# Two-layer mixer trunk with dense feed-forward and mixture-of-experts layers

A Trainium2 kernel in Tile, and a series of changes to it. Each change is traced through the code, then its result is given.

The kernel keeps the residual `xT` in SBUF with features on the partitions and runs mixer, dense feed-forward, mixer and an eight-expert layer in turn. Most weights arrive by `nc.sync.dma_start` into `raw` tiles, and `split` turns each chunk into a rounded `hi` and a remainder `lo`, so that three TensorE matmuls replace one full-precision product in a PSUM bank. `Flow.step` prepares one chunk ahead of the matmuls, and after each chunk one closure is popped from `flow.queue`, which carries side work such as norm statistics, convolutions, the recurrence and attention heads. Slots and tracked tile dependencies order the engines, and the scheduler may move ready work ahead of blocked work. The expert layer gathers up to 128 tokens per expert with one-hot matmuls, adds weighted results into `self.acc`, and repeats under `tc.If(most > CAP)` for the overflow.

## The inputs

The reference program's inputs, by name, type and shape:

~~~text
x: float32 [1, 256, 1024]
norm_mix: float32 [2, 1024]
w_in: float32 [2, 1024, 7168]
conv_a_w: float32 [2, 3, 512]
wo_a: float32 [2, 512, 1024]
q_norm: float32 [2, 64]
k_norm: float32 [2, 64]
wo_b: float32 [2, 512, 1024]
conv_c_w: float32 [2, 4, 512]
conv_c_b: float32 [2, 512]
rg_w_r: float32 [2, 8, 64, 64]
rg_b_r: float32 [2, 512]
rg_w_i: float32 [2, 8, 64, 64]
rg_b_i: float32 [2, 512]
rg_lambda: float32 [2, 512]
wo_c: float32 [2, 512, 1024]
w_o: float32 [2, 1024, 1024]
norm_ffn: float32 [2, 1024]
ffn_w_gate: float32 [1, 1024, 2816]
ffn_w_up: float32 [1, 1024, 2816]
ffn_w_down: float32 [1, 2816, 1024]
moe_router: float32 [1, 1024, 8]
moe_w_gate: float32 [1, 8, 1024, 3584]
moe_w_up: float32 [1, 8, 1024, 3584]
moe_w_down: float32 [1, 8, 3584, 1024]
~~~

## The kernel

This version passes the check below.

~~~python
from collections import deque
import numpy as np
import concourse.bass as bass
import concourse.tile as tile
from concourse import mybir
from concourse._compat import with_exitstack
F32 = mybir.dt.float32
FR = mybir.dt.float32r
I32 = mybir.dt.int32
AF = mybir.ActivationFunctionType
OP = mybir.AluOpType
AX = mybir.AxisListType
PSUM = bass.MemoryType.PSUM
P = 128
D = 1024
KT = 8
S = 256
L = 2
NH = 8
NE = 8
F1 = 2816
FT1 = F1 // P
F2 = 3584
NC2 = F2 // 512
EPS = 1e-6
CAP = 128
RAWS = 4
K_ID, K_SUT, K_IOTA, K_MASK = 0, 128, 256, 384
K_COS = 640
K_SIN = 896
K_HSEL = 1152
K_TRI = 1154
K_N = 1218
Q_NM = 0
Q_NF = 16
Q_CA = 32
Q_CC = 56
Q_CB = 88
Q_BR = 96
Q_BI = 104
Q_LAM = 112
Q_QK = 120
Q_RT = 128
Q_N = 192
SWAP = list(range(8, 16)) + list(range(8)) + list(range(16, 32))
XA, BA, CA, QQ, KK, VV, XC, GC, GATE = range(9)
def _b(ap, pos, shape):
    return ap.unsqueeze(pos).to_broadcast(shape)
@with_exitstack
def trunk(ctx, tc, xt, cst, par, rgw, w_in, w_br, w_o, f_gu, f_d, m_g, m_u, m_d, out):
    nc = tc.nc
    dve, act, pe = nc.vector, nc.scalar, nc.tensor
    const = ctx.enter_context(tc.tile_pool(name="const", bufs=1))
    state = ctx.enter_context(tc.tile_pool(name="state", bufs=1))
    raws = ctx.enter_context(tc.tile_pool(name="raws", bufs=3))
    parts = ctx.enter_context(tc.tile_pool(name="parts", bufs=3))
    acts = ctx.enter_context(tc.tile_pool(name="acts", bufs=2))
    xT = state.tile([P, KT, S], F32, name="xT")
    par_t = const.tile([P, Q_N], F32, name="par_t")
    cst_t = const.tile([P, K_N], F32, name="cst_t")
    ones = const.tile([P, P], F32, name="ones")
    nc.gpsimd.memset(ones, 1.0)
    act.dma_start(par_t, par)
    for j in range(4):
        act.dma_start(xT[:, 2 * j:2 * j + 2], xt[:, 2 * j:2 * j + 2])
    act.dma_start(cst_t, cst)
    ident = cst_t[:, K_ID:K_ID + P]
    sut = cst_t[:, K_SUT:K_SUT + P]
    iota = cst_t[:, K_IOTA:K_IOTA + P]
    mask = cst_t[:, K_MASK:K_MASK + 256]
    cosT = cst_t[:, K_COS:K_COS + 256]
    sinT = cst_t[:, K_SIN:K_SIN + 256]
    hsel = cst_t[:, K_HSEL:K_HSEL + 2]
    tri = cst_t[:, K_TRI:K_TRI + 64].rearrange("p (a b) -> p a b", a=8)
    router = par_t[:, Q_RT:Q_RT + 64].rearrange("p (k e) -> p k e", k=KT)
    eps_t = const.tile([P, 1], F32, name="eps_t")
    dve.memset(eps_t, EPS)
    sp2 = const.tile([P, 8], F32, name="sp2")
    sp4 = const.tile([P, 8], F32, name="sp4")
    hb = const.tile([P, 16], F32, name="hb")
    def softplus_consts():
        lam = par_t[:, Q_LAM:Q_LAM + 8]
        dve.tensor_scalar(hb, par_t[:, Q_BR:Q_BR + 16], 0.5, None, OP.mult)
        t = [const.tile([P, 8], F32, name=f"spt{i}") for i in range(5)]
        a, e, s, q, w = t
        dve.tensor_scalar(a, lam, -1.0, None, OP.mult)
        dve.tensor_tensor(a, a, lam, OP.max)
        act.activation(e, a, AF.Exp, scale=-1.0)
        dve.tensor_scalar(s, e, 2.0, None, OP.add)
        dve.reciprocal(s, s)
        dve.tensor_tensor(s, s, e, OP.mult)
        dve.tensor_tensor(q, s, s, OP.mult)
        dve.memset(w, 1.0 / 15)
        for n in (13, 11, 9, 7, 5, 3, 1):
            dve.tensor_tensor(w, w, q, OP.mult)
            dve.tensor_scalar(w, w, 1.0 / n, None, OP.add)
        dve.tensor_tensor(w, w, s, OP.mult)
        dve.tensor_scalar(a, lam, -1.0, 0.0, OP.mult, OP.max)
        dve.tensor_scalar(w, w, 2.0, None, OP.mult)
        dve.tensor_tensor(w, w, a, OP.add)
        dve.tensor_scalar(sp2, w, -2.0, None, OP.mult)
        dve.tensor_scalar(sp4, w, -4.0, None, OP.mult)
    U = 1024
    def load(src, n, pieces=1):
        raw = raws.tile([P, 4096], F32, tag="raw", name="raw")
        step = n // pieces
        for i in range(pieces):
            nc.sync.dma_start(raw[:, i * step:(i + 1) * step], src[:, i * step:(i + 1) * step])
        return raw
    def split(raw, o, n):
        hi = parts.tile([P, U], FR, tag="whi", name="whi")
        lo = parts.tile([P, U], FR, tag="wlo", name="wlo")
        r = raw[:, o:o + n]
        act.copy(hi[:, :n], r)
        dve.tensor_tensor(lo[:, :n], r, hi[:, :n].bitcast(F32), OP.subtract)
        return hi, lo
    def mm3(ps, wh, wl, xh, xl, first, last):
        pe.matmul(ps, wh, xh, start=first, stop=False)
        pe.matmul(ps, wh, xl, start=False, stop=False)
        pe.matmul(ps, wl, xh, start=False, stop=last)
    def split_act(hi, lo, src, scale=None):
        if scale is None:
            act.copy(hi, src)
            dve.tensor_tensor(lo, src, hi.bitcast(F32), OP.subtract)
        else:
            act.activation(hi, src, AF.Copy, scale=scale)
            dve.scalar_tensor_tensor(lo, src, scale, hi.bitcast(F32), OP.mult, OP.subtract)
    psums = []
    def bank(tag, bufs, name):
        return psums[-1].tile([P, 512], F32, tag=tag, bufs=bufs, name=name)
    def bank2(tag, bufs, name):
        return bank(tag, bufs, name).rearrange("p (a b) -> p a b", a=2)
    class Flow:
        def __init__(self):
            self.next = None
            self.queue = deque()
        def push(self, *fs):
            self.queue.extend(fs)
        def flush(self, n=None):
            while self.queue and (n is None or n > 0):
                self.queue.popleft()()
                n = None if n is None else n - 1
        def until(self, mark):
            while mark not in done:
                self.queue.popleft()()
        def step(self, prep, mm, fill=1):
            cur, self.next = self.next, (prep(), mm, fill)
            if cur is not None:
                cur[1](cur[0])
                self.flush(cur[2])
        def end(self):
            cur, self.next = self.next, None
            if cur is not None:
                cur[1](cur[0])
                self.flush(cur[2])
    flow = Flow()
    done = set()
    def blocks(src, nk, xs, evac, pieces=1, fill=1):
        st = {}
        def prep(i):
            def f():
                if i == 0:
                    st["raw"] = load(src, nk * 512, pieces)
                return split(st["raw"], i * U, U)
            return f
        def mm(i):
            def f(w):
                xh, xl = xs()
                hi, lo = w
                n = U // (nk * P)
                for b in range(n):
                    blk_ = i * n + b
                    if blk_ % 2 == 0:
                        st["ps"] = bank2("mm", 4, "ps_mm")
                    for k in range(nk):
                        o = (b * nk + k) * P
                        mm3(st["ps"][:, blk_ % 2], hi[:, o:o + P], lo[:, o:o + P], xh[:, k], xl[:, k], k == 0, k == nk - 1)
                    if blk_ % 2 == 1:
                        evac(blk_ // 2, st["ps"])
            return f
        for i in range(nk * 512 // U):
            flow.step(prep(i), mm(i), fill)
    class Norm:
        def __init__(self, col):
            self.g = par_t[:, col:col + KT]
            self.xh = acts.tile([P, KT, S], FR, tag="hh", name="xgh")
            self.xl = acts.tile([P, KT, S], FR, tag="hl", name="xgl")
            self.ps = bank("sm", 3, "ps_st")
        def pair(self, j):
            for k in (2 * j, 2 * j + 1):
                split_act(self.xh[:, k], self.xl[:, k], xT[:, k], self.g[:, k:k + 1])
            sq = acts.tile([P, 2, S], F32, tag="sq", bufs=2, name="sq")
            act.activation(sq, xT[:, 2 * j:2 * j + 2], AF.Square)
            def sums():
                for b in range(2):
                    pe.matmul(self.ps[:, :S], ones, sq[:, b], start=j + b == 0, stop=j == 3 and b == 1)
            flow.push(sums)
        def finish(self):
            rstd = acts.tile([P, S], F32, tag="rstd", name="rstd")
            act.activation(rstd, self.ps[:, :S], AF.Sqrt, bias=eps_t, scale=1.0 / D)
            dve.reciprocal(rstd, rstd)
            self._rb = _b(rstd, 1, [P, 2, S])
            done.add(id(self))
        @property
        def rb(self):
            flow.until(id(self))
            return self._rb
        def raw_parts(self):
            return self.xh, self.xl
        def parts(self):
            return self.hh, self.hl
        def normed(self):
            def one(j):
                def f():
                    if j == 0:
                        self.hh = acts.tile([P, KT, S], FR, tag="hh", name="nh")
                        self.hl = acts.tile([P, KT, S], FR, tag="hl", name="nl")
                    t = acts.tile([P, 2, S], F32, tag="sq", bufs=2, name="xr")
                    dve.tensor_tensor(t, xT[:, 2 * j:2 * j + 2], self.rb, OP.mult)
                    for b in range(2):
                        k = 2 * j + b
                        split_act(self.hh[:, k], self.hl[:, k], t[:, b], self.g[:, k:k + 1])
                return f
            return [one(j) for j in range(4)]
    class Norms:
        def __init__(self, col):
            self.col = col
        def pair(self, j):
            if j == 0:
                self.norm = Norm(self.col)
            self.norm.pair(j)
            if j == 3:
                flow.push(self.norm.finish)
    def mixer(l, norm, mp):
        def t2(name, bufs=2, dt=F32):
            return mp.tile([P, 2, S], dt, tag=name, bufs=bufs, name=name)
        rg_t = mp.tile([P, 2, 4, P], F32, tag="rg", name="rg")
        act.dma_start(rg_t, rgw[l])
        xcp = mp.tile([P, 4, S + 3], F32, tag="xcp", name="xcp")
        nc.gpsimd.memset(xcp[:, :, 0:3], 0.0)
        xcv = [t2("xcv") for _ in range(2)]
        gl = [t2("gl") for _ in range(2)]
        ccw = par_t[:, Q_CC + 16 * l:Q_CC + 16 * l + 16].rearrange("p (k b) -> p k b", k=4)
        ccb = par_t[:, Q_CB + 4 * l:Q_CB + 4 * l + 4]
        def ev_xc(j, ps):
            dve.tensor_tensor(xcp[:, 2 * j:2 * j + 2, 3:S + 3], ps, norm.rb, OP.mult)
            def conv():
                for b in range(2):
                    f = 2 * j + b
                    o = xcv[j][:, b]
                    act.activation(o, xcp[:, f, 3:S + 3], AF.Identity, bias=ccb[:, f:f + 1], scale=ccw[:, 3, f:f + 1])
                    for k in range(3):
                        dve.scalar_tensor_tensor(o, xcp[:, f, k:k + S], ccw[:, k, f:f + 1], o, OP.mult, OP.add)
            flow.push(conv)
        def ev_gc(j, ps):
            g = gl[j]
            dve.tensor_tensor(g, ps, norm.rb, OP.mult)
            def gelu():
                w = t2("gw", 1)
                act.activation(w, g, AF.Square, scale=0.044715 ** 0.5)
                dve.scalar_tensor_tensor(w, w, 1.0, g, OP.add, OP.mult)
                act.activation(w, w, AF.Tanh, scale=0.7978845608028654)
                dve.scalar_tensor_tensor(g, w, 1.0, g, OP.add, OP.mult)
            flow.push(gelu)
        ch = mp.tile([P, 4, S], FR, tag="brh", bufs=2, name="ch")
        cl = mp.tile([P, 4, S], FR, tag="brl", bufs=2, name="cl")
        def recur(j):
            st = {}
            def gates():
                z = [bank2("sm", 3, "ps_z") for _ in range(2)]
                tr, ti = t2("l1", 1), t2("l2", 1)
                for i, t in ((0, tr), (1, ti)):
                    for b in range(2):
                        pe.matmul(z[i][:, b], rg_t[:, i, 2 * j + b], xcv[j][:, b], start=True, stop=True)
                    for b in range(2):
                        c = 8 * i + 4 * l + 2 * j + b
                        act.activation(t[:, b], z[i][:, b], AF.Tanh, bias=hb[:, c:c + 1], scale=0.5)
                st.update(tr=tr, ti=ti)
            def decay():
                tr, ti = st["tr"], st["ti"]
                a, w = t2("l3", 1), t2("l4", 1)
                for b in range(2):
                    f = 4 * l + 2 * j + b
                    act.activation(a[:, b], tr[:, b], AF.Exp, bias=sp4[:, f:f + 1], scale=sp4[:, f:f + 1])
                    act.activation(tr[:, b], tr[:, b], AF.Tanh, bias=sp2[:, f:f + 1], scale=sp2[:, f:f + 1])
                dve.scalar_tensor_tensor(w, a, 1.0, tr, OP.add, OP.mult)
                dve.tensor_scalar(w, w, 0.0, None, OP.min)
                dve.tensor_scalar(a, w, 1.0, None, OP.add)
                dve.scalar_tensor_tensor(w, a, 1.0, w, OP.add, OP.mult)
                dve.scalar_tensor_tensor(ti, ti, 1.0, xcv[j], OP.add, OP.mult)
                act.activation(w, w, AF.Sqrt, scale=-1.0)
                st.update(a=a, w=w)
            def scan():
                a, w, ti, tr = st["a"], st["w"], st["ti"], st["tr"]
                dve.tensor_tensor(ti, ti, w, OP.mult)
                for b in range(2):
                    dve.tensor_tensor_scan(tr[:, b], a[:, b], ti[:, b], 0.0, op0=OP.mult, op1=OP.add)
                dve.scalar_tensor_tensor(ti, gl[j], 0.25, tr, OP.mult, OP.mult)
                split_act(ch[:, 2 * j:2 * j + 2], cl[:, 2 * j:2 * j + 2], ti)
                if j == 1:
                    done.add(f"c{l}")
            return [gates, decay, scan]
        cv = {}
        qk = [[None] * 2 for _ in range(2)]
        ps_st = bank("at", 1, "ps_q")
        ps_s = ps_st[:, 0:32].rearrange("p (i t h) -> p i t h", i=2, t=2)
        def ev_qk(i):
            gain = par_t[:, Q_QK + 4 * l + 2 * i:Q_QK + 4 * l + 2 * i + 2]
            def ev(j, ps):
                sh = t2("sh", 1)
                sq = t2("sq2", 1)
                r = mp.tile([P, 2, S], F32, tag=f"qk{i}{j}", name=f"qk{i}{j}")
                act.activation(sq, ps, AF.Square)
                dve.stream_shuffle(sh, ps, SWAP)
                dve.scalar_tensor_tensor(r, ps, gain[:, 0:1], _b(cosT, 1, [P, 2, S]), OP.mult, OP.mult)
                def sums():
                    for b in range(2):
                        for tt in range(2):
                            f = 2 * j + b
                            pe.matmul(ps_s[:, i, tt, 2 * f:2 * f + 2], sq[:, b, tt * P:tt * P + P], hsel, start=True, stop=True)
                flow.push(sums)
                dve.scalar_tensor_tensor(sh, sh, gain[:, 1:2], _b(sinT, 1, [P, 2, S]), OP.mult, OP.mult)
                dve.tensor_tensor(r, r, sh, OP.add)
                qk[i][j] = r
            return ev
        rqk = mp.tile([P, 2, 2, 8], F32, tag="rqk", name="rqk")
        rq = rqk[:, 0]
        def qk_stats():
            act.activation(rqk, ps_s, AF.Sqrt, bias=eps_t)
            dve.reciprocal(rqk, rqk)
            kx = mp.tile([P, 2, 8, 64], F32, tag="xcp", name="kx")
            for t in range(2):
                act.copy(kx[:, t], _b(rqk[:, 1, t], 2, [P, 8, 64]))
            cv["kx"] = kx
        def k_scale(j):
            def f():
                pk = bank2("sm", 3, "ps_k")
                for b in range(2):
                    f_ = 2 * j + b
                    for t in range(2):
                        w = cv["kx"][:, t, 2 * f_:2 * f_ + 2].rearrange("p h d -> p (h d)")
                        pe.matmul(pk[:, b, t * P:t * P + P], w, ident, start=True, stop=True)
                dve.tensor_tensor(qk[1][j], qk[1][j], pk, OP.mult)
            return f
        v = mp.tile([P, 2, 512], F32, tag="v", name="v")
        def values():
            st = {}
            def prep(i):
                def f():
                    if i == 0:
                        st["raw"] = load(w_in[l, VV], 4096)
                        st["ps"] = [bank("mm", 4, "ps_v") for _ in range(2)]
                    return split(st["raw"], i * U, U)
                return f
            def mm(i):
                def f(w):
                    hi, lo = w
                    hh, hl = norm.parts()
                    for t in range(2):
                        ts = slice(t * P, t * P + P)
                        for k in (2 * i, 2 * i + 1):
                            o = (k % 2) * 512
                            pe.matmul(st["ps"][t], hh[:, k, ts], hi[:, o:o + 512], start=k == 0, stop=False)
                            pe.matmul(st["ps"][t], hh[:, k, ts], lo[:, o:o + 512], start=False, stop=False)
                            pe.matmul(st["ps"][t], hl[:, k, ts], hi[:, o:o + 512], start=False, stop=k == KT - 1)
                    if i == 3:
                        for t in range(2):
                            act.copy(v[:, t], st["ps"][t])
                return f
            for i in range(4):
                flow.step(prep(i), mm(i))
        def ev_xa(j, ps):
            if j == 0:
                cv["xa"] = [t2("xcv") for _ in range(2)]
                cv["ua"] = mp.tile([P, 4, S + 2], F32, tag="xcp", name="ua")
                nc.gpsimd.memset(cv["ua"][:, :, 0:2], 0.0)
                cv["ah"] = mp.tile([P, 4, S], FR, tag="brh", bufs=2, name="ah")
                cv["al"] = mp.tile([P, 4, S], FR, tag="brl", bufs=2, name="al")
            act.copy(cv["xa"][j], ps)
        caw = par_t[:, Q_CA + 12 * l:Q_CA + 12 * l + 12].rearrange("p (k b) -> p k b", k=3)
        def ev_ca(j, ps):
            ua, xa = cv["ua"], cv["xa"]
            dve.tensor_tensor(ua[:, 2 * j:2 * j + 2, 2:S + 2], xa[j], ps, OP.mult)
            for b in range(2):
                f = 2 * j + b
                o = xa[j][:, b]
                act.activation(o, ua[:, f, 2:S + 2], AF.Copy, scale=caw[:, 2, f:f + 1])
                for k in range(2):
                    dve.scalar_tensor_tensor(o, ua[:, f, k:k + S], caw[:, k, f:f + 1], o, OP.mult, OP.add)
        def ev_ba(j, ps):
            w = t2("gw", 1)
            dve.tensor_tensor(w, cv["xa"][j], ps, OP.mult)
            split_act(cv["ah"][:, 2 * j:2 * j + 2], cv["al"][:, 2 * j:2 * j + 2], w)
        bo = {}
        def head(h):
            f = h // 2
            pb = slice(64 * (h % 2), 64 * (h % 2) + 64)
            st = {}
            def scores():
                if h == 0:
                    bo["h"] = mp.tile([P, 4, S], FR, tag="brh", bufs=2, name="bh")
                    bo["l"] = mp.tile([P, 4, S], FR, tag="brl", bufs=2, name="bl")
                q, k = qk[0][f // 2][pb, f % 2], qk[1][f // 2][pb, f % 2]
                ps = bank("at", 1, "ps_s")
                pe.matmul(ps[:, 0:128], q[:, 0:128], k[:, 0:128], start=True, stop=True)
                pe.matmul(ps[:, 128:384], q[:, 128:256], k, start=True, stop=True)
                sm = mp.tile([P, 384], F32, tag="sm", bufs=2, name="sm")
                mx = mp.tile([P, 6], F32, tag="mx", bufs=4, name="mx")
                dve.tensor_tensor_reduce(sm[:, 0:128], ps[:, 0:128], mask[:, 128:256], rq[:, 0, h:h + 1], -3e38,
                                         OP.add, OP.max, mx[:, 0:1])
                dve.tensor_tensor_reduce(sm[:, 128:384], ps[:, 128:384], mask, rq[:, 1, h:h + 1], -3e38,
                                         OP.add, OP.max, mx[:, 1:2])
                dve.tensor_scalar(mx[:, 0:2], mx[:, 0:2], -0.125, None, OP.mult)
                for t, sl in ((0, slice(0, 128)), (1, slice(128, 384))):
                    act.activation(sm[:, sl], sm[:, sl], AF.Exp, bias=mx[:, t:t + 1], scale=0.125,
                                   accum_out=mx[:, 2 + t:3 + t])
                dve.reciprocal(mx[:, 4:6], mx[:, 2:4])
                for t, sl in ((0, slice(0, 128)), (1, slice(128, 384))):
                    act.activation(sm[:, sl], sm[:, sl], AF.Copy, scale=mx[:, 4 + t:5 + t])
                st["sm"] = sm
            def turn():
                pt = bank("sm", 3, "ps_pt")
                for i in range(3):
                    pe.transpose(pt[:, i * P:i * P + P], st["sm"][:, i * P:i * P + P], ident)
                st["pT"] = mp.tile([P, 384], F32, tag="pT", bufs=2, name="pT")
                act.copy(st["pT"], pt[:, 0:384])
            def values():
                if h % 2 == 0:
                    bo["ps"] = bank("sm", 3, "ps_o")
                po, pT = bo["ps"], st["pT"]
                v0, v1 = v[:, 0, h * 64:h * 64 + 64], v[:, 1, h * 64:h * 64 + 64]
                pe.matmul(po[pb, 0:128], v0, pT[:, 0:128], start=True, stop=True)
                pe.matmul(po[pb, 128:256], v0, pT[:, 128:256], start=True, stop=False)
                pe.matmul(po[pb, 128:256], v1, pT[:, 256:384], start=False, stop=True)
                if h % 2 == 1:
                    split_act(bo["h"][:, f], bo["l"][:, f], po[:, 0:256])
                if h == NH - 1:
                    done.add(f"b{l}")
            return scores, turn, values
        mg = mp.tile([P, KT, S], F32, tag="mg", name="mg")
        mo = {}
        def branch(i, n, ys, mark=None):
            sig = {}
            for hf in range(2):
                def ev_g(j, ps):
                    t = t2("gt", 3)
                    act.activation(t, ps, AF.Tanh, scale=0.5)
                    sig[j] = t
                def ev_y(j, ps, hf=hf):
                    q = 4 * hf + 2 * j
                    m = mg[:, q:q + 2]
                    if n == 0:
                        dve.scalar_tensor_tensor(m, sig[j], 1.0, ps, OP.add, OP.mult)
                    else:
                        dve.scalar_tensor_tensor(sig[j], sig[j], 1.0, ps, OP.add, OP.mult)
                        dve.tensor_tensor(m, m, sig[j], OP.add)
                    if n == 2:
                        if q == 0:
                            mo["h"] = acts.tile([P, KT, S], FR, tag="hh", name="mh")
                            mo["l"] = acts.tile([P, KT, S], FR, tag="hl", name="ml")
                        split_act(mo["h"][:, q:q + 2], mo["l"][:, q:q + 2], m, 0.5)
                blocks(w_in[l, GATE + 2 * i + hf], KT, norm.parts, ev_g)
                if mark is not None:
                    flow.until(mark)
                blocks(w_br[l, i, hf], 4, ys, ev_y)
        flow.push(*norm.normed())
        blocks(w_in[l, XC], KT, norm.raw_parts, ev_xc, pieces=4 if l == 0 else 1)
        blocks(w_in[l, GC], KT, norm.raw_parts, ev_gc)
        if l == 0:
            flow.push(softplus_consts)
        blocks(w_in[l, QQ], KT, norm.parts, ev_qk(0))
        flow.push(*recur(0), *recur(1))
        blocks(w_in[l, KK], KT, norm.parts, ev_qk(1))
        values()
        flow.push(qk_stats, k_scale(0), k_scale(1))
        hs = [head(h) for h in range(NH)]
        for h in range(NH + 2):
            for i in range(3):
                if 0 <= h - i < NH:
                    flow.push(hs[h - i][i])
        branch(2, 0, lambda: (ch, cl), f"c{l}")
        blocks(w_in[l, XA], KT, norm.parts, ev_xa)
        blocks(w_in[l, CA], KT, norm.parts, ev_ca)
        blocks(w_in[l, BA], KT, norm.parts, ev_ba)
        branch(0, 1, lambda: (cv["ah"], cv["al"]))
        branch(1, 2, lambda: (bo["h"], bo["l"]), f"b{l}")
        flow.end()
        return lambda: (mo["h"], mo["l"])
    def mix_out(l, ms, after):
        for hf in range(2):
            def ev_o(j, ps, hf=hf):
                q = 4 * hf + 2 * j
                dve.tensor_tensor(xT[:, q:q + 2], xT[:, q:q + 2], ps, OP.add)
                after(q // 2)
            blocks(w_o[l, hf], KT, ms, ev_o)
        flow.end()
    def ffn(norm, after, fp):
        th = fp.tile([P, FT1, S], FR, name="th")
        tl = fp.tile([P, FT1, S], FR, name="tl")
        flow.push(*norm.normed())
        hold = {}
        def ev(c, late):
            def f(j, ps):
                if j == 0:
                    s = fp.tile([P, 2, S], F32, tag="s", bufs=2, name="s")
                    if not late:
                        dve.tensor_tensor(s, ps, norm.rb, OP.mult)
                        act.activation(s, s, AF.Silu)
                    else:
                        act.activation(s, ps, AF.Silu)
                    hold["s"] = s
                else:
                    s = hold["s"]
                    if not late:
                        dve.tensor_tensor(s, s, norm.rb, OP.mult)
                    dve.tensor_tensor(s, s, ps, OP.mult)
                    split_act(th[:, 2 * c:2 * c + 2], tl[:, 2 * c:2 * c + 2], s)
            return f
        for c in range(F1 // 256):
            late = c > 1
            blocks(f_gu[c], KT, norm.parts if late else norm.raw_parts, ev(c, late))
        for m in range(KT):
            st = {}
            tiles = [(o, min(8, FT1 - o)) for o in range(0, FT1, 8)]
            def prep(i, m=m, st=st):
                def f():
                    if i == 0:
                        st["raw"] = load(f_d[m], FT1 * P)
                    return split(st["raw"], tiles[i][0] * P, tiles[i][1] * P)
                return f
            def mm(i, m=m, st=st):
                def f(w):
                    hi, lo = w
                    if i == 0:
                        st["ps"] = bank("mm", 4, "ps_d")
                    for n in range(tiles[i][1]):
                        k = tiles[i][0] + n
                        mm3(st["ps"][:, :S], hi[:, n * P:n * P + P], lo[:, n * P:n * P + P], th[:, k], tl[:, k],
                            k == 0, k == FT1 - 1)
                    if i == 2:
                        dve.tensor_tensor(xT[:, m], xT[:, m], st["ps"][:, :S], OP.add)
                        if m % 2 == 1:
                            after(m // 2)
                return f
            for i in range(3):
                flow.step(prep(i), mm(i))
        flow.end()
    class Moe:
        def __init__(self, ep):
            self.ep = ep
            self.n_raw = 0
            self.g = par_t[:, Q_NF + 8:Q_NF + 16]
        def tile(self, shape, name, dt=F32, bufs=1, tag=None):
            return self.ep.tile(shape, dt, tag=tag or name, bufs=bufs, name=name)
        def pair(self, j):
            if j == 0:
                self.xg = self.tile([P, KT, S], "xg", tag="xh")
                self.h2h = acts.tile([P, 2, D], FR, tag="hh", name="h2h")
                self.h2l = acts.tile([P, 2, D], FR, tag="hl", name="h2l")
                self.ps_l = [bank("sm", 3, "ps_l") for _ in range(2)]
                self.ps_v = [bank(t, b, "ps_v") for t, b in (("sm", 3), ("at", 1))]
            sq = acts.tile([P, 2, S], F32, tag="sq", bufs=2, name="sq")
            act.activation(sq, xT[:, 2 * j:2 * j + 2], AF.Square)
            for k in (2 * j, 2 * j + 1):
                dve.tensor_scalar(self.xg[:, k], xT[:, k], self.g[:, k:k + 1], None, OP.mult)
            def sums():
                for b in range(2):
                    k = 2 * j + b
                    for t in range(2):
                        ts = slice(t * P, t * P + P)
                        pe.matmul(self.ps_l[t][:, 0:8], self.xg[:, k, ts], router[:, k], start=k == 0, stop=k == KT - 1)
                        pe.matmul(self.ps_v[t][:, 0:1], sq[:, b, ts], ones[:, 0:1], start=k == 0, stop=k == KT - 1)
            def turn():
                ps = bank2("mm", 4, "ps_tr")
                for t in range(2):
                    for b in range(2):
                        pe.transpose(ps[:, t, b * P:b * P + P], self.xg[:, 2 * j + b, t * P:t * P + P], ident)
                c = slice(256 * j, 256 * j + 256)
                split_act(self.h2h[:, :, c], self.h2l[:, :, c], ps)
            flow.push(sums, turn)
        def route(self):
            T = self.tile
            lg = T([P, 2, 8], "lg")
            for t in range(2):
                dve.tensor_copy(lg[:, t], self.ps_l[t][:, 0:8])
            gt, eq, sel = T([P, 2, 8, 8], "gt"), T([P, 2, 8, 8], "eq"), T([P, 2, 8], "sel")
            la, lb = _b(lg, 2, [P, 2, 8, 8]), _b(lg, 3, [P, 2, 8, 8])
            dve.tensor_tensor(gt, la, lb, OP.is_gt)
            dve.tensor_tensor(eq, la, lb, OP.is_equal)
            dve.tensor_tensor(eq, eq, _b(tri, 1, [P, 2, 8, 8]), OP.mult)
            dve.tensor_tensor(gt, gt, eq, OP.add)
            dve.tensor_reduce(sel, gt, AX.X, OP.add)
            dve.tensor_scalar(sel, sel, 1.5, None, OP.is_lt)
            ps_r = bank("at", 1, "ps_r")
            pe.matmul(ps_r[:, 0:8], sut, sel[:, 0], start=True, stop=True)
            pe.matmul(ps_r[:, 8:16], sut, sel[:, 1], start=True, stop=False)
            pe.matmul(ps_r[:, 8:16], ones, sel[:, 0], start=False, stop=True)
            self.rk = T([P, 2, 8], "rk")
            dve.scalar_tensor_tensor(self.rk, ps_r[:, 0:16].rearrange("p (t e) -> p t e", t=2), 1.0, sel, OP.add, OP.mult)
            self.lg, self.sel, self.ps_r = lg, sel, ps_r
        def weigh(self):
            T = self.tile
            lg, sel, ps_r = self.lg, self.sel, self.ps_r
            rt = T([P, 2], "rt")
            for t in range(2):
                act.activation(rt[:, t:t + 1], self.ps_v[t][:, 0:1], AF.Sqrt, bias=eps_t, scale=1.0 / D)
            dve.reciprocal(rt, rt)
            pe.matmul(ps_r[:, 16:24], ones, sel[:, 0], start=True, stop=False)
            pe.matmul(ps_r[:, 16:24], ones, sel[:, 1], start=False, stop=True)
            cmax, self.cint = T([P, 1], "cmax"), T([P, 1], "cint", I32)
            dve.tensor_reduce(cmax, ps_r[:, 16:24], AX.X, OP.max)
            dve.tensor_copy(self.cint, cmax)
            cf, m1 = T([P, 2, 8], "cf"), T([P, 2], "m1")
            dve.tensor_tensor(lg, lg, _b(rt, 2, [P, 2, 8]), OP.mult)
            dve.tensor_reduce(m1, lg, AX.X, OP.max)
            dve.tensor_tensor(cf, lg, _b(m1, 2, [P, 2, 8]), OP.subtract)
            act.activation(cf, cf, AF.Exp)
            dve.tensor_tensor(cf, cf, sel, OP.mult)
            dve.tensor_reduce(m1, cf, AX.X, OP.add)
            dve.reciprocal(m1, m1)
            dve.tensor_tensor(cf, cf, _b(m1, 2, [P, 2, 8]), OP.mult)
            self.rt, self.cf = rt, cf
        def start_acc(self):
            self.acc = self.tile([P, 2, D], "acc")
            for t in range(2):
                for q in range(2):
                    ps = bank("sm", 2, "ps_tr")
                    for i in range(4):
                        pe.transpose(ps[:, i * P:i * P + P], xT[:, 4 * q + i, t * P:t * P + P], ident)
                    act.copy(self.acc[:, t, 512 * q:512 * q + 512], ps)
        def gather(self, p, rk):
            oh = self.tile([P, 2, 2, P], "oh", FR, bufs=2)
            for t in range(2):
                for e in range(2):
                    dve.tensor_scalar(oh[:, t, e], iota, rk[:, t, 2 * p + e:2 * p + e + 1], None, OP.is_equal)
            if p % 2 == 0:
                xh = acts.tile([P, KT, 2, P], FR, tag="hh", name="xh")
                xl = acts.tile([P, KT, 2, P], FR, tag="hl", name="xl")
            else:
                xh = self.tile([P, KT, 2, P], "xh", FR)
                xl = self.tile([P, KT, 2, P], "xl", FR)
            fs = []
            for f in range(KT):
                def one(f=f):
                    ps = bank2("sm", 2, "ps_x")
                    for i, src in ((0, self.h2h), (1, self.h2l)):
                        for t in range(2):
                            pe.matmul(ps[:, i], src[:, t, f * P:f * P + P], oh[:, t].rearrange("p e s -> p (e s)"),
                                      start=t == 0, stop=t == 1)
                    act.copy(xh[:, f].rearrange("p e s -> p (e s)"), ps[:, 0])
                    dve.tensor_copy(xl[:, f].rearrange("p e s -> p (e s)"), ps[:, 1])
                fs.append(one)
            return xh, xl, oh, fs
        def slot_rstd(self, p, oh):
            ps = bank("sm", 2, "ps_rs")
            for e in range(2):
                for t in range(2):
                    pe.matmul(ps[:, e:e + 1], oh[:, t, e].bitcast(F32), self.rt[:, t:t + 1], start=t == 0, stop=t == 1)
            rs = self.tile([P, 2], "rs", bufs=2)
            dve.tensor_copy(rs, ps[:, 0:2])
            return rs
        def coefs(self, e, rk):
            cc = self.tile([P, 2, P], "cc")
            for t in range(2):
                dve.tensor_scalar(cc[:, t], iota, rk[:, t, e:e + 1], self.cf[:, t, e:e + 1], OP.is_equal, OP.mult)
            ps = bank("sm", 2, "ps_c")
            for t in range(2):
                pe.transpose(ps[:, t * P:t * P + P], cc[:, t], ident)
            ct = self.tile([P, S], "ct", bufs=2)
            act.copy(ct, ps[:, 0:S])
            return ct
        def raw(self, src):
            r = self.n_raw % RAWS
            self.n_raw += 1
            raw = (raws if r < 3 else self.ep).tile([P, 4096], F32, tag="raw", bufs=3 if r < 3 else RAWS - 3, name="raw")
            nc.sync.dma_start(raw, src)
            return raw
        def experts(self, rk, first):
            st = {}
            def gate_up(e, c, i):
                tiles = []
                src = (m_g, m_u)[i]
                hold = {}
                def prep(n):
                    def f():
                        if n == 0:
                            hold["raw"] = self.raw(src[e, c])
                        return split(hold["raw"], n * U, U)
                    return f
                def mm(n):
                    def f(w):
                        hi, lo = w
                        xh, xl = st["x", e // 2][:2]
                        if n == 0:
                            hold["ps"] = bank("gu", 4, "ps_gu")
                        ps = hold["ps"]
                        for k in (2 * n, 2 * n + 1):
                            o = (k % 2) * 512
                            pe.matmul(ps, xh[:, k, e % 2], hi[:, o:o + 512], start=k == 0, stop=False)
                            pe.matmul(ps, xh[:, k, e % 2], lo[:, o:o + 512], start=False, stop=False)
                            pe.matmul(ps, xl[:, k, e % 2], hi[:, o:o + 512], start=False, stop=k == KT - 1)
                        if n == 3:
                            rs = st["rs", e // 2][:, e % 2:e % 2 + 1]
                            if i == 0:
                                s = self.tile([P, 512], "s", bufs=2)
                                act.activation(s, ps, AF.Silu, scale=rs)
                                st["s", e, c] = s
                            else:
                                s = st["s", e, c]
                                dve.scalar_tensor_tensor(s, ps, rs, s, OP.mult, OP.mult)
                    return f
                for n in range(4):
                    flow.step(prep(n), mm(n))
            def turn(e, c):
                s = st["s", e, c]
                ps = bank("sm", 2, "ps_tt")
                for i in range(4):
                    pe.transpose(ps[:, i * P:i * P + P], s[:, i * P:i * P + P], ident)
                th = self.tile([P, 512], "th", FR, bufs=2)
                tl = self.tile([P, 512], "tl", FR, bufs=2)
                split_act(th, tl, ps)
                st["t", e, c] = th, tl
            def down(e, c):
                hold = {}
                def prep(n):
                    def f():
                        if n == 0:
                            hold["raw"] = self.raw(m_d[e, c])
                        return split(hold["raw"], n * U, U)
                    return f
                def mm(n):
                    def f(w):
                        hi, lo = w
                        if c == 0 and n == 0:
                            st["y", e] = [bank("y", 2, "ps_y") for _ in range(2)]
                        th, tl = st["t", e, c]
                        ts = slice(n * P, n * P + P)
                        for q in range(2):
                            a, z = c == 0 and n == 0, c == NC2 - 1 and n == 3
                            os, y = slice(q * 512, q * 512 + 512), st["y", e][q]
                            pe.matmul(y, th[:, ts], hi[:, os], start=a, stop=False)
                            pe.matmul(y, th[:, ts], lo[:, os], start=False, stop=False)
                            pe.matmul(y, tl[:, ts], hi[:, os], start=False, stop=z)
                        if c == NC2 - 1 and n == 3:
                            y = self.tile([P, D], "y")
                            for q in range(2):
                                act.copy(y[:, q * 512:q * 512 + 512], st["y", e][q])
                            st["ys", e] = y
                    return f
                for n in range(4):
                    flow.step(prep(n), mm(n))
            def combine(e, q, t):
                def f():
                    ps = bank("sm", 2, "ps_cb")
                    pe.matmul(ps, st["ct", e][:, t * P:t * P + P], st["ys", e][:, q * 512:q * 512 + 512], start=True, stop=True)
                    a = self.acc[:, t, q * 512:q * 512 + 512]
                    dve.tensor_tensor(a, a, ps, OP.add)
                return f
            def begin(p):
                def f():
                    xh, xl, oh, fs = self.gather(p, rk)
                    st["x", p] = xh, xl, oh
                    flow.queue.extendleft(reversed(fs + [lambda: st.__setitem__(("rs", p), self.slot_rstd(p, oh))]))
                return f
            seq = [(e, c) for e in range(NE) for c in range(NC2)]
            begin(0)()
            if first:
                fs = [flow.queue.popleft() for _ in range(KT)]
                for f in fs:
                    f()
                self.weigh()
                flow.push(self.start_acc)
                flow.flush(1)
            else:
                flow.flush()
            for n, (e, c) in enumerate(seq):
                gate_up(e, c, 0)
                if n:
                    turn(*seq[n - 1])
                gate_up(e, c, 1)
                if n:
                    down(*seq[n - 1])
                    if c == 0:
                        flow.push(*[combine(e - 1, q, t) for q in range(2) for t in range(2)])
                if c == 2:
                    flow.push(lambda e=e: st.__setitem__(("ct", e), self.coefs(e, rk)))
                if c == 3 and e % 2 == 1 and e + 1 < NE:
                    flow.push(begin(e // 2 + 1))
            turn(*seq[-1])
            down(*seq[-1])
            flow.end()
            flow.flush()
            for q in range(2):
                for t in range(2):
                    combine(NE - 1, q, t)()
    with tc.tile_pool(name="psA", bufs=1, space=PSUM) as ps:
        psums.append(ps)
        norm = Norm(Q_NM)
        for j in range(4):
            norm.pair(j)
        flow.push(norm.finish)
        with tc.tile_pool(name="mix0", bufs=1) as pool:
            ms = mixer(0, norm, pool)
        nxt = Norms(Q_NF)
        mix_out(0, ms, nxt.pair)
        norm = nxt.norm
        nxt = Norms(Q_NM + 8)
        with tc.tile_pool(name="ffn", bufs=1) as pool:
            ffn(norm, nxt.pair, pool)
        with tc.tile_pool(name="mix1", bufs=1) as pool:
            ms = mixer(1, nxt.norm, pool)
        ep = ctx.enter_context(tc.tile_pool(name="moe", bufs=1))
        m = Moe(ep)
        mix_out(1, ms, m.pair)
        flow.flush()
        m.route()
    with tc.tile_pool(name="psB", bufs=1, space=PSUM) as ps:
        psums.append(ps)
        m.experts(m.rk, True)
        def store():
            for t in range(2):
                for q in range(2):
                    c = slice(512 * q, 512 * q + 512)
                    nc.sync.dma_start(out[t * P:t * P + P, c], m.acc[:, t, c])
        store()
        rk2 = m.tile([P, 2, 8], "rk2")
        dve.tensor_scalar(rk2, m.rk, float(-CAP), None, OP.add)
        most = nc.values_load(m.cint[0:1, 0:1], min_val=0, max_val=S)
        with tc.If(most > CAP):
            m.experts(rk2, False)
            store()
def _consts():
    c = np.zeros((P, K_N), np.float32)
    p = np.arange(P)
    c[:, K_ID:K_ID + P] = np.eye(P)
    d = p % 64
    c[:, K_SUT:K_SUT + P] = p[:, None] < p[None, :]
    c[:, K_IOTA:K_IOTA + P] = p[None, :] + 1
    c[:, K_MASK + P:K_MASK + 2 * P] = np.where(p[None, :] <= p[:, None], 0.0, -1e30)
    inv = np.float32(500000.0) ** (-np.arange(0, 16, 2, dtype=np.float32) / np.float32(16))
    ang = np.arange(S, dtype=np.float32)[None, :] * inv.astype(np.float32)[:, None]
    cos, sin = np.cos(ang), np.sin(ang)
    c[:, K_COS:K_COS + S] = 1.0
    for m in range(P):
        if d[m] < 16:
            c[m, K_COS:K_COS + S] = cos[d[m] % 8]
            c[m, K_SIN:K_SIN + S] = sin[d[m] % 8] * (-1.0 if d[m] < 8 else 1.0)
    c[:, K_HSEL] = (p < 64) / 64.0
    c[:, K_HSEL + 1] = (p >= 64) / 64.0
    e = np.arange(8)
    c[:, K_TRI:K_TRI + 64] = (e[None, :] < e[:, None]).reshape(1, 64)
    return c
def _feat(a, n):
    a = np.asarray(a)
    a = a.reshape(a.shape[:-1] + (n, P))
    return np.moveaxis(a, -1, 0).reshape(P, -1)
def _layout(i):
    i = {k: np.asarray(v) for k, v in i.items()}
    d = np.arange(64)
    partner = np.where(d < 8, d + 8, np.where(d < 16, d - 8, d))
    qk = []
    for l in range(L):
        for g in (i["q_norm"][l], i["k_norm"][l]):
            qk += [np.tile(g, 2), np.tile(g[partner], 2)]
    par = np.concatenate([
        _feat(i["norm_mix"], 8), _feat(i["norm_ffn"], 8), _feat(i["conv_a_w"], 4), _feat(i["conv_c_w"], 4),
        _feat(i["conv_c_b"], 4), _feat(i["rg_b_r"], 4), _feat(i["rg_b_i"], 4), _feat(i["rg_lambda"], 4),
        np.stack(qk, 1), i["moe_router"][0].reshape(KT, P, NE).transpose(1, 0, 2).reshape(P, 64)], 1)
    rg = np.zeros((L, P, 2, 4, P), np.float32)
    for n, w in enumerate((i["rg_w_r"], i["rg_w_i"])):
        for b in range(8):
            o = 64 * (b % 2)
            rg[:, o:o + 64, n, b // 2, o:o + 64] = w[:, b]
    def cols(w, width):
        k, n = w.shape[-2:]
        w = w.reshape(w.shape[:-2] + (k // P, P, n // width, width))
        m = w.ndim
        return w.transpose(tuple(range(m - 4)) + (m - 2, m - 3, m - 4, m - 1))
    def fixed(w):
        c = cols(w, P)
        s = c.shape
        c = c.reshape(s[:-4] + (s[-4] // 4, 4) + s[-3:])
        c = np.moveaxis(c, -4, -3)
        return c.reshape(c.shape[:-3] + (-1,))
    w_in = fixed(i["w_in"]).copy()
    w_in[:, VV] = cols(i["w_in"], 512)[:, VV].reshape(L, P, 4096)
    w_br = np.stack([fixed(i[n]) for n in ("wo_a", "wo_b", "wo_c")], 1)
    w_o = fixed(i["w_o"])
    g, u = (cols(i[n][0], P).reshape(F1 // 256, 2, P, 1024) for n in ("ffn_w_gate", "ffn_w_up"))
    f_gu = np.concatenate([g, u], 1).transpose(0, 2, 1, 3).reshape(F1 // 256, P, 4096)
    f_d = cols(i["ffn_w_down"][0], P).reshape(KT, P, FT1 * P)
    m_g, m_u = (cols(i[n][0], 512).reshape(NE, NC2, P, 4096) for n in ("moe_w_gate", "moe_w_up"))
    m_d = i["moe_w_down"][0].reshape(NE, NC2, 4, P, D).transpose(0, 1, 3, 2, 4).reshape(NE, NC2, P, 4096)
    xt = i["x"][0].T.reshape(KT, P, S).transpose(1, 0, 2)
    a = dict(xt=xt, cst=_consts(), par=par, rgw=rg, w_in=w_in, w_br=w_br, w_o=w_o, f_gu=f_gu, f_d=f_d, m_g=m_g, m_u=m_u, m_d=m_d)
    return {k: np.ascontiguousarray(v) for k, v in a.items()}
def kernel(**inputs):
    import concourse.bacc as bacc
    from concourse.bass_utils import run_bass_kernel_spmd
    arrays = {f"in_{k}": v for k, v in _layout(inputs).items()}
    nc = bacc.Bacc("TRN2", target_bir_lowering=False, num_devices=1)
    args = [nc.dram_tensor(k, a.shape, mybir.dt.from_np(a.dtype), kind="ExternalInput").ap() for k, a in arrays.items()]
    args.append(nc.dram_tensor("out_0_dram", (S, D), F32, kind="ExternalOutput").ap())
    with tile.TileContext(nc) as tc:
        trunk(tc, *args)
    r = run_bass_kernel_spmd(nc, [arrays], core_ids=[0])
    return r.results[0]["out_0_dram"].reshape(1, S, D)
~~~

## The check

Each version is built for the chip and then run in the instruction-level simulator with its race detector on. The run must end, and the outputs must be finite and agree with the reference within bounds. A version can fail by a data race (a PSUM bank conflict among them), a semaphore race, a deadlock, NaN or inf, wrong values, a read of memory that it has not written, or a refusal by the build. The simulator fills memory that was never written with NaN and refuses most reads of bytes that still belong to an earlier tile. Tile gives a tile its slot at its first write; tiles of one tag take their slots in the order in which the code first writes them, while other ready work may be reordered; a deadlock over slots is found when the kernel is built.

## Change 1, to the kernel above

~~~diff
--- before.py
+++ after.py
@@ -798,6 +798,7 @@
         norm = Norm(Q_NM)
         for j in range(4):
             norm.pair(j)
+            flow.flush()
         flow.push(norm.finish)
         with tc.tile_pool(name="mix0", bufs=1) as pool:
             ms = mixer(0, norm, pool)
~~~

The first norm now flushes the flow queue after each `norm.pair(j)`, so each `sums` is written in the code directly after its pair. Two things are to be checked: whether the queue holds only that pair's `sums` at each flush, and whether the matmuls into `self.ps` still run as one group from `start` to `stop` before `finish` reads it.

`flow.queue` starts empty, and no line before this loop pushes to it: `softplus_consts` is only defined there, and `Norm(Q_NM)` only names its tiles. Each `norm.pair(j)` makes one `flow.push(sums)`, and `flow.flush()` with `n=None` pops until nothing is left. So each of the four flushes calls exactly one closure, with its own `j` and its own `sq`, and `self.next` is untouched.

The four closures write 8 matmuls into `self.ps[:, :S]`, in the order of `j` and then `b`. Only the first has `start` true and only the eighth has `stop` true. The tile is `[P, 512]` F32, a whole 2 KiB bank. The Trainium skill's page "PSUM — Partial Sum Buffer" states that a starting matmul clears the written-bits of its bank and that later ones add where the bits are set; no other group shares this bank. `flow.push(norm.finish)` follows the fourth flush, so its Sqrt reads `self.ps` after the eighth matmul through a tracked dependency. The second XC step pops it before `ev_xc` asks for `norm.rb`.

Verdict: it passes the check.

Result: the version passed the check.

## Change 2, to the kernel above

~~~diff
--- before.py
+++ after.py
@@ -25,6 +25,7 @@
 EPS = 1e-6
 CAP = 128
 RAWS = 4
+AHEAD = 2
 K_ID, K_SUT, K_IOTA, K_MASK = 0, 128, 256, 384
 K_COS = 640
 K_SIN = 896
@@ -132,10 +133,18 @@
         return bank(tag, bufs, name).rearrange("p (a b) -> p a b", a=2)
     class Flow:
         def __init__(self):
-            self.next = None
+            self.ahead = deque()
             self.queue = deque()
+            self.lag = []
         def push(self, *fs):
             self.queue.extend(fs)
+        def soon(self, *fs):
+            self.lag.extend(fs)
+        def settle(self):
+            while self.lag:
+                lag, self.lag = self.lag, []
+                for f in lag:
+                    f()
         def flush(self, n=None):
             while self.queue and (n is None or n > 0):
                 self.queue.popleft()()
@@ -144,15 +153,19 @@
             while mark not in done:
                 self.queue.popleft()()
         def step(self, prep, mm, fill=1):
-            cur, self.next = self.next, (prep(), mm, fill)
-            if cur is not None:
-                cur[1](cur[0])
-                self.flush(cur[2])
+            self.ahead.append((prep(), mm, fill))
+            if len(self.ahead) > AHEAD:
+                self.run()
+        def run(self):
+            w, mm, fill = self.ahead.popleft()
+            lag, self.lag = self.lag, []
+            mm(w)
+            for f in lag:
+                f()
+            self.flush(fill)
         def end(self):
-            cur, self.next = self.next, None
-            if cur is not None:
-                cur[1](cur[0])
-                self.flush(cur[2])
+            while self.ahead:
+                self.run()
     flow = Flow()
     done = set()
     def blocks(src, nk, xs, evac, pieces=1, fill=1):
@@ -194,16 +207,14 @@
             def sums():
                 for b in range(2):
                     pe.matmul(self.ps[:, :S], ones, sq[:, b], start=j + b == 0, stop=j == 3 and b == 1)
-            flow.push(sums)
+            flow.soon(sums)
         def finish(self):
             rstd = acts.tile([P, S], F32, tag="rstd", name="rstd")
             act.activation(rstd, self.ps[:, :S], AF.Sqrt, bias=eps_t, scale=1.0 / D)
             dve.reciprocal(rstd, rstd)
             self._rb = _b(rstd, 1, [P, 2, S])
-            done.add(id(self))
         @property
         def rb(self):
-            flow.until(id(self))
             return self._rb
         def raw_parts(self):
             return self.xh, self.xl
@@ -230,7 +241,7 @@
                 self.norm = Norm(self.col)
             self.norm.pair(j)
             if j == 3:
-                flow.push(self.norm.finish)
+                flow.soon(self.norm.finish)
     def mixer(l, norm, mp):
         def t2(name, bufs=2, dt=F32):
             return mp.tile([P, 2, S], dt, tag=name, bufs=bufs, name=name)
@@ -318,7 +329,7 @@
                         for tt in range(2):
                             f = 2 * j + b
                             pe.matmul(ps_s[:, i, tt, 2 * f:2 * f + 2], sq[:, b, tt * P:tt * P + P], hsel, start=True, stop=True)
-                flow.push(sums)
+                flow.soon(sums)
                 dve.scalar_tensor_tensor(sh, sh, gain[:, 1:2], _b(sinT, 1, [P, 2, S]), OP.mult, OP.mult)
                 dve.tensor_tensor(r, r, sh, OP.add)
                 qk[i][j] = r
@@ -577,7 +588,7 @@
                         pe.transpose(ps[:, t, b * P:b * P + P], self.xg[:, 2 * j + b, t * P:t * P + P], ident)
                 c = slice(256 * j, 256 * j + 256)
                 split_act(self.h2h[:, :, c], self.h2l[:, :, c], ps)
-            flow.push(sums, turn)
+            flow.soon(sums, turn)
         def route(self):
             T = self.tile
             lg = T([P, 2, 8], "lg")
@@ -746,6 +757,7 @@
                             for q in range(2):
                                 act.copy(y[:, q * 512:q * 512 + 512], st["y", e][q])
                             st["ys", e] = y
+                            flow.push(*[combine(e, q, t) for q in range(2) for t in range(2)])
                     return f
                 for n in range(4):
                     flow.step(prep(n), mm(n))
@@ -780,8 +792,6 @@
                 gate_up(e, c, 1)
                 if n:
                     down(*seq[n - 1])
-                    if c == 0:
-                        flow.push(*[combine(e - 1, q, t) for q in range(2) for t in range(2)])
                 if c == 2:
                     flow.push(lambda e=e: st.__setitem__(("ct", e), self.coefs(e, rk)))
                 if c == 3 and e % 2 == 1 and e + 1 < NE:
@@ -790,15 +800,13 @@
             down(*seq[-1])
             flow.end()
             flow.flush()
-            for q in range(2):
-                for t in range(2):
-                    combine(NE - 1, q, t)()
     with tc.tile_pool(name="psA", bufs=1, space=PSUM) as ps:
         psums.append(ps)
         norm = Norm(Q_NM)
         for j in range(4):
             norm.pair(j)
-        flow.push(norm.finish)
+            flow.settle()
+        norm.finish()
         with tc.tile_pool(name="mix0", bufs=1) as pool:
             ms = mixer(0, norm, pool)
         nxt = Norms(Q_NF)
@@ -812,6 +820,7 @@
         ep = ctx.enter_context(tc.tile_pool(name="moe", bufs=1))
         m = Moe(ep)
         mix_out(1, ms, m.pair)
+        flow.settle()
         flow.flush()
         m.route()
     with tc.tile_pool(name="psB", bufs=1, space=PSUM) as ps:
@@ -901,7 +910,7 @@
     nc = bacc.Bacc("TRN2", target_bir_lowering=False, num_devices=1)
     args = [nc.dram_tensor(k, a.shape, mybir.dt.from_np(a.dtype), kind="ExternalInput").ap() for k, a in arrays.items()]
     args.append(nc.dram_tensor("out_0_dram", (S, D), F32, kind="ExternalOutput").ap())
-    with tile.TileContext(nc) as tc:
+    with tile.TileContext(nc) as tc, tc.manual_schedule():
         trunk(tc, *args)
     r = run_bass_kernel_spmd(nc, [arrays], core_ids=[0])
     return r.results[0]["out_0_dram"].reshape(1, S, D)
~~~

The flow now looks two steps ahead, statistics go through a `lag` list, `combine` is pushed from `down`, `rb` no longer calls `flow.until`, and the kernel is built under `tc.manual_schedule()`. Two things are to be checked: whether every `finish` runs before the first read of its `rb`, and whether the "at" slot of `ps_v` is released, in code order, before the first write of `ps_r`.

For the first norm, `flow.settle()` runs each `sums`, and `norm.finish()` is then called outright. For the later two, `pair(3)` falls in the last `run` of `flow.end()`, leaving `sums` and `finish` in `self.lag`. The next phase's first `run` calls `mm(0)`, which evacuates nothing at block 0, then the lag, then `flush`. Every `finish` therefore precedes its first `rb`.

`self.ps_v[1]` holds the only "at" slot, and its one reader is the Sqrt into `rt` in `weigh`. `route` writes `pe.matmul(ps_r[:, 0:8], sut, sel[:, 0], start=True, stop=True)`, also tag "at", before that. Under `tc.manual_schedule()` each engine keeps code order, and the Trainium skill's page "PSUM — Partial Sum Buffer" calls the ScalarE queue strict FIFO. The matmul waits for the Sqrt. The Sqrt stands behind eight copies into `xh`. Those read `ps_x`, built from `oh`, from `rk`, from `ps_r`: the circle is closed.

Meanwhile expert loads fill the 3 "raw" slots of `raws`. Their `split` copies stand behind the same Sqrt, so the next such load waits too.

Verdict: it deadlocks.

Result: the version deadlocked.

~~~text
DeadlockException: Deadlock detected!
Tile ps_r_7657 (needed by I-7658, InstMatmult from kernel.py::606) is waiting for a slot of tag 'at' of pool 'psA' (bufs=1); all of that tag's slots are held by ps_v_7400.
Tile raw_7956 (needed by I-7957, InstDMACopy from kernel.py::687) is waiting for a slot of tag 'raw' (without tag= or offset=, a tile's tag is its name) of pool 'raws' (bufs=3); all of that tag's slots are held by raw_7757, raw_7813, raw_7858.
If the tiles on a line above must be live at the same time, raise bufs= for their tag or give some of them another tag.
  line 913, in kernel: with tile.TileContext(nc) as tc, tc.manual_schedule():
~~~

## Change 3, on top of change 1

~~~diff
--- before.py
+++ after.py
@@ -25,6 +25,7 @@
 EPS = 1e-6
 CAP = 128
 RAWS = 4
+AHEAD = 2
 K_ID, K_SUT, K_IOTA, K_MASK = 0, 128, 256, 384
 K_COS = 640
 K_SIN = 896
@@ -132,10 +133,18 @@
         return bank(tag, bufs, name).rearrange("p (a b) -> p a b", a=2)
     class Flow:
         def __init__(self):
-            self.next = None
+            self.ahead = deque()
             self.queue = deque()
+            self.lag = []
         def push(self, *fs):
             self.queue.extend(fs)
+        def soon(self, *fs):
+            self.lag.extend(fs)
+        def settle(self):
+            while self.lag:
+                lag, self.lag = self.lag, []
+                for f in lag:
+                    f()
         def flush(self, n=None):
             while self.queue and (n is None or n > 0):
                 self.queue.popleft()()
@@ -144,15 +153,16 @@
             while mark not in done:
                 self.queue.popleft()()
         def step(self, prep, mm, fill=1):
-            cur, self.next = self.next, (prep(), mm, fill)
-            if cur is not None:
-                cur[1](cur[0])
-                self.flush(cur[2])
+            self.ahead.append((prep(), mm, fill))
+            if len(self.ahead) > AHEAD:
+                self.run()
+        def run(self):
+            w, mm, fill = self.ahead.popleft()
+            mm(w)
+            self.flush(fill)
         def end(self):
-            cur, self.next = self.next, None
-            if cur is not None:
-                cur[1](cur[0])
-                self.flush(cur[2])
+            while self.ahead:
+                self.run()
     flow = Flow()
     done = set()
     def blocks(src, nk, xs, evac, pieces=1, fill=1):
@@ -746,6 +756,7 @@
                             for q in range(2):
                                 act.copy(y[:, q * 512:q * 512 + 512], st["y", e][q])
                             st["ys", e] = y
+                            flow.push(*[combine(e, q, t) for q in range(2) for t in range(2)])
                     return f
                 for n in range(4):
                     flow.step(prep(n), mm(n))
@@ -780,8 +791,6 @@
                 gate_up(e, c, 1)
                 if n:
                     down(*seq[n - 1])
-                    if c == 0:
-                        flow.push(*[combine(e - 1, q, t) for q in range(2) for t in range(2)])
                 if c == 2:
                     flow.push(lambda e=e: st.__setitem__(("ct", e), self.coefs(e, rk)))
                 if c == 3 and e % 2 == 1 and e + 1 < NE:
@@ -790,9 +799,6 @@
             down(*seq[-1])
             flow.end()
             flow.flush()
-            for q in range(2):
-                for t in range(2):
-                    combine(NE - 1, q, t)()
     with tc.tile_pool(name="psA", bufs=1, space=PSUM) as ps:
         psums.append(ps)
         norm = Norm(Q_NM)
@@ -902,7 +908,7 @@
     nc = bacc.Bacc("TRN2", target_bir_lowering=False, num_devices=1)
     args = [nc.dram_tensor(k, a.shape, mybir.dt.from_np(a.dtype), kind="ExternalInput").ap() for k, a in arrays.items()]
     args.append(nc.dram_tensor("out_0_dram", (S, D), F32, kind="ExternalOutput").ap())
-    with tile.TileContext(nc) as tc:
+    with tile.TileContext(nc) as tc, tc.manual_schedule():
         trunk(tc, *args)
     r = run_bass_kernel_spmd(nc, [arrays], core_ids=[0])
     return r.results[0]["out_0_dram"].reshape(1, S, D)
~~~

The flow now looks two steps ahead, `combine` is pushed from `down`, and the kernel is built under `tc.manual_schedule()`, while `sums` stay on the queue. Two things are to be checked: whether each queued `sums` in `ev_qk` is issued before the next write to the single `sq2` slot, and whether `ps_v` gives up the "at" slot, in code order, before `ps_r` is first written.

`t2("sq2", 1)` gives one slot, freed only by the matmuls of `sums`, and each `run` pops one closure. After the QQ steps, `recur(0)` and `recur(1)` queue six closures. QQ's second pair then writes `sq2` and pushes its `sums` behind them. That `run` and the next pop `gates` and `decay`. KK's first pair now writes `sq2` again, with the earlier `sums` still fifth in the queue.

Under `tc.manual_schedule()` the engines keep code order. ACT's Square waits for that `sums`, which is popped only after the first two `mm` steps of `values`. Those matmuls need `whi` from `act.copy` in `split`, written behind the Square on ACT, so the circle closes. Loads then fill the three "raw" slots, since their splits stand behind the Square too.

`ps_v[1]` keeps the one "at" slot until the Sqrt in `weigh`, while `route` writes `ps_r` earlier, and that Sqrt follows copies that depend on `ps_r`. This is a second fault, but layer 0's mixer comes long before `route`, so `sq2` stops the build first.

Verdict: it deadlocks.

Result: the version deadlocked.

~~~text
DeadlockException: Deadlock detected!
Tile sq2_699 (needed by I-701, InstActivation from kernel.py::323) is waiting for a slot of tag 'sq2' (without tag= or offset=, a tile's tag is its name) of pool 'mix0' (bufs=1); all of that tag's slots are held by sq2_610.
Tile raw_1043 (needed by I-1044, InstDMACopy from kernel.py::109) is waiting for a slot of tag 'raw' (without tag= or offset=, a tile's tag is its name) of pool 'raws' (bufs=3); all of that tag's slots are held by raw_712, raw_847, raw_961.
If the tiles on a line above must be live at the same time, raise bufs= for their tag or give some of them another tag.
  line 911, in kernel: with tile.TileContext(nc) as tc, tc.manual_schedule():
~~~

## Change 4, on top of change 1

This one passes the check and is taken as given; later changes start from it.

~~~diff
--- before.py
+++ after.py
@@ -25,6 +25,7 @@
 EPS = 1e-6
 CAP = 128
 RAWS = 4
+AHEAD = 2
 K_ID, K_SUT, K_IOTA, K_MASK = 0, 128, 256, 384
 K_COS = 640
 K_SIN = 896
~~~

## Change 5, on top of change 4

~~~diff
--- before.py
+++ after.py
@@ -799,7 +799,6 @@
         norm = Norm(Q_NM)
         for j in range(4):
             norm.pair(j)
-            flow.flush()
         flow.push(norm.finish)
         with tc.tile_pool(name="mix0", bufs=1) as pool:
             ms = mixer(0, norm, pool)
~~~

The `flow.flush()` after each `norm.pair(j)` of the first norm is removed, so its four `sums` wait on the queue until the mixer's steps pop them. Two things are to be checked: whether the third and fourth `sq` tiles can get one of two slots although the `sums` reading the earlier ones come later in the code, and whether `finish` follows all four `sums` and precedes every use of `rb`.

The tag "sq" has `bufs=2`, and four pairs write a tile of it before any `sums` is popped. The first `sums` needs `ones`, its own `sq` and `self.ps`, which is the first "sm" tile written; it needs nothing from the third pair. The kernel is built by `with tile.TileContext(nc) as tc:` alone, so ready work may be reordered. While the third Square lacks a slot, the first two statistics matmuls are ready and may be issued ahead of the XC matmuls written before them, which need no `sq` tile either. They free the slot for the third tile, and the second `sums` frees one for the fourth. No wait leads back to itself.

The queue on entering the XC steps is four `sums`, `finish`, then four closures of `normed`. The second step runs `mm(0)`, which evacuates nothing, and pops the first `sums`. The third runs `mm(1)`, whose `ev_xc` asks for `norm.rb`. There `flow.until(id(self))` pops three more `sums` and then `finish`, which sets `_rb` before it is returned. All 8 matmuls precede `finish`, and the `normed` closures stand behind it.

Verdict: it passes the check.

Result: the version passed the check.
